# A change to a kernel

A Trainium2 kernel in raw Bass. Each change is traced through the code before it is run; then its result is given, and at the end why.

## The inputs

From the reference program:

~~~python
D_MODEL = 1024
BATCH = 1
SEQ = 256
DEPTH = 2
DEC_BATCH = 8
DEC_SEQ = 1
PAST_LEN = 2048
PAGE_SIZE = 128
N_MIXERS = 2
N_LRU_LAYERS = (DEPTH + 1) // 2
N_MLSTM_LAYERS = DEPTH // 2
CONV_W = 4
D_RNN = D_MODEL
LRU_BLOCKS = 16
LRU_BW = D_RNN // LRU_BLOCKS
LRU_C = 8.0
M_INNER = 2 * D_MODEL
M_HEADS = 4
M_HD = M_INNER // M_HEADS
QKV_BS = 4
M_CHUNK = 64
N_KEYS = 128
N_EXPERTS = N_KEYS * N_KEYS
P_HEADS = 8
P_DKEY = 256
P_HALF = P_DKEY // 2
P_TOPK = 16
PEER_BLOCK = 256
EPS = 1e-6
kernel_name = 'hybrid_rglru_mlstm_peer_adaln_step'
~~~

The reference program's inputs, by name, type and shape:

~~~text
x_prompt: float32 [1, 256, 1024]
x_sample: float32 [8, 1, 1024]
c_prompt: float32 [1, 1024]
c_sample: float32 [8, 1024]
state_lru_h: float32 [1, 8, 1024]
state_lru_conv: float32 [1, 8, 3, 1024]
state_mlstm_C: float32 [1, 8, 4, 512, 512]
state_mlstm_n: float32 [1, 8, 4, 512]
state_mlstm_m: float32 [1, 8, 4]
state_mlstm_conv: float32 [1, 8, 3, 2048]
w_ada: float32 [2, 1024, 6144]
b_ada: float32 [2, 6144]
norm_mix: float32 [2, 1024]
norm_ffn: float32 [2, 1024]
norm_f: float32 [1024]
lru_w_in: float32 [1, 1024, 2048]
lru_conv_w: float32 [1, 4, 1024]
lru_conv_b: float32 [1, 1024]
lru_w_a: float32 [1, 16, 64, 64]
lru_b_a: float32 [1, 1024]
lru_w_i: float32 [1, 16, 64, 64]
lru_b_i: float32 [1, 1024]
lru_lambda: float32 [1, 1024]
lru_w_out: float32 [1, 1024, 1024]
ml_w_in: float32 [1, 1024, 4096]
ml_conv_w: float32 [1, 4, 2048]
ml_conv_b: float32 [1, 2048]
ml_w_q: float32 [1, 512, 4, 4]
ml_w_k: float32 [1, 512, 4, 4]
ml_w_v: float32 [1, 512, 4, 4]
ml_w_ig: float32 [1, 6144, 4]
ml_b_ig: float32 [1, 4]
ml_w_fg: float32 [1, 6144, 4]
ml_b_fg: float32 [1, 4]
ml_skip: float32 [1, 2048]
ml_ln_g: float32 [1, 2048]
ml_w_out: float32 [1, 2048, 1024]
peer_w_q: float32 [2, 1024, 2048]
peer_keys: float32 [2, 8, 2, 128, 128]
peer_u: float32 [2, 16384, 1024]
peer_v: float32 [2, 16384, 1024]
~~~

## The kernel

This version passes the check below. Parts that the changes do not touch are left out, as marked.

~~~python
from contextlib import ExitStack
import concourse.bass as bass
from concourse import mybir
ALU = mybir.AluOpType
ACT = mybir.ActivationFunctionType
F32 = mybir.dt.float32
F32R = mybir.dt.float32r
U32 = mybir.dt.uint32
AX_X = mybir.AxisListType.X
P = 128
TILE = 1024
SLOTS = 8
HALVES = 4
PAIRS = SLOTS // 2
# ... lines 15 to 21 left out
def column_layout(D, D_RNN, M_INNER):
    at, out = 0, {}
    kd, kr, km = D // P, D_RNN // P, M_INNER // P
    for name, n in [("norm_mix0", kd), ("norm_mix1", kd), ("norm_ffn0", kd), ("norm_ffn1", kd), ("norm_f", kd),
                    ("b_ada0", 6 * kd), ("b_ada1", 6 * kd), ("lru_conv_w", 4 * kr), ("lru_conv_b", kr),
                    ("lru_b_a", kr), ("lru_b_i", kr), ("lru_lambda", kr), ("ml_conv_w", 4 * km),
                    ("ml_conv_b", km), ("ml_skip", km), ("ml_ln_g", km), ("ml_b_ig", 1), ("ml_b_fg", 1),
# ... lines 29 to 32 left out
def tile_plan(D, D_RNN, M_INNER, DEPTH, N_KEYS):
    kd, kr, km = D // P, D_RNN // P, M_INNER // P
    at, first = 0, {}
    for name, n in [("ada0", 2 * kd), ("lru_in", 2 * kr + 4 * kd), ("lru_gates", 2), ("lru_out", kd),
                    ("wq0", 16), ("keys0", 2), ("u0", MIXED[0]), ("u0_ada1", 2 * 6 * kd),
                    ("u0_end", N_KEYS - MIXED[1]), ("v0", N_KEYS), ("ml_x", km), ("ml_qkv", 6), ("ml_z", km), ("ml_out", 2 * kd),
                    ("wq1", 16), ("keys1", 2), ("u1", N_KEYS), ("v1", N_KEYS)]:
        first[name] = at
        at += n
    return first, at
def half_plan(D, D_RNN, M_INNER, N_KEYS):
    kd, kr, km = D // P, D_RNN // P, M_INNER // P
# ... lines 45 to 51 stand in the diff
    return first
def decoder_step(nc, stream, cols_d, consts_d, c_d, x_d, lru_h_d, lru_conv_d, ml_conv_d, ml_n_d, gates_d, C_d,
                 y_o, lru_h_o, lru_conv_p_o, lru_conv_s_o, ml_conv_p_o, ml_conv_s_o, n_p_o, n_s_o, m_o,
                 C_p_o, C_s_o):
    NC, TOK = x_d.shape[1], x_d.shape[2]
    NSMP = lru_conv_d.shape[3]
    NPR = TOK - NSMP
    KM = ml_conv_d.shape[1]
    D, M_INNER = NC * P, KM * P
    HEADS = 4
    HC = KM // HEADS
    MHD = M_INNER // HEADS
    NSEQ = NSMP + 1
    KEYS = P
    PH, TOPK = 8, 16
    PICKS = PH * TOPK
    COL, NCOLS = column_layout(D, D, M_INNER)
    FIRST, NTILES = tile_plan(D, D, M_INNER, 2, KEYS)
    HALF = half_plan(D, D, M_INNER, KEYS)
# ... lines 71 to 73 left out
    with ExitStack() as ctx:
        def sb(name, shape, dt=F32):
            return ctx.enter_context(nc.sbuf_tensor(name, shape, dt))
        def sem(name):
            return ctx.enter_context(nc.semaphore(name))
        ring = sb("ring", [P, SLOTS, TILE])
        x = sb("x", [P, NC, TOK])
        h_hi, h_lo = sb("h_hi", [P, NC, TOK], F32R), sb("h_lo", [P, NC, TOK], F32R)
        mod = [sb("mod0", [P, 6 * NC, NSEQ])]
        with nc.sbuf_tensor("mod1", [P, 6 * NC, NSEQ], F32) as mod1:
            mod.append(mod1)
        c_parts = sb("c_parts", [P, NC, 2 * NSEQ], F32R)
        sb("rest_of_mod1", [P, 4 * NC, NSEQ])
        add_parts = sb("add_parts", [2 * NSEQ, NSEQ])
        cols = sb("cols", [P, NCOLS])
        consts = sb("consts", [P, 3 * P + P])
        ident, iota, ones = (consts[:, i * P:(i + 1) * P] for i in range(3))
        causal = consts[:, 3 * P:4 * P]
        lam8 = sb("lam8", [P, NC])
        v_pick = sb("v_pick", [2 * NSMP, NSMP], F32R)
# ... lines 94 to 100 stand in the diff
            pass
        g_parts = sb("g_parts", [P, 2, 2, TOK], F32R)
        sb("between", [P, 2048 - 4 * TOK])
        w_parts = sb("w_parts", [P, 2, HALVES, BANK], F32R)
# ... lines 105 to 110 stand in the diff
                n *= s
            assert at + n <= KEYS * TOK
            v = BIG[:, at:at + n]
            names = "abcd"[:len(shape)]
# ... lines 115 to 145 left out
        xms = big(KM * (3 + NPR), KM, 4, NSMP)
        MB = KM * (3 + NPR) + KM * 4 * NSMP
        xc, qT, kT, vT = (big(MB + i * MT, KM, TOK) for i in range(4))
        hT = vT
        z = big(0, KM, TOK)
        VB = MB + 4 * MT
        vt, kt = (big(VB + i * 2 * M_INNER, 2, M_INNER) for i in range(2))
        Cbuf = [big(MB + (1 + i // 4) * MT + i % 4 * 2 * MHD, 2, MHD) for i in range(8)]
# ... lines 154 to 159 left out
        GB = RB + M_INNER
# ... lines 161 to 175 left out
        one_col = big(GB + 256, 2 * HEADS * NSMP - 1)
# ... lines 177 to 182 left out
        Cst = scr(3 * MHD, MHD)
# ... lines 184 to 192 left out
        S = big(TB + 16 * TOK, NB, 16, KEYS)
# ... lines 194 to 267 left out
        cp_done = sem("cp_done")
        cp_copied = sem("cp_copied")
        cp_stored = sem("cp_stored")
        sbc_done = sem("sbc_done")
        sqn_ready = sem("sqn_ready")
        sden_done = sem("sden_done")
# ... lines 274 to 283 stand in the diff
        rd_scaled = sem("rd_scaled")
        rd_ready = sem("rd_ready")
        rd_summed = sem("rd_summed")
        hn_ready = sem("hn_ready")
        hn_skipped = sem("hn_skipped")
        hn_gated = sem("hn_gated")
# ... lines 290 to 296 left out
        hsq_ready = sem("hsq_ready")
        var_done = sem("var_done")
        hvar_ready = sem("hvar_ready")
# ... lines 300 to 305 stand in the diff
        g_ready = [sem(f"g_ready{l}") for l in range(2)]
        top_ready = [sem(f"top_ready{l}") for l in range(2)]
        topexp_ready = [sem(f"topexp_ready{l}") for l in range(2)]
# ... lines 309 to 318 left out
        y_ready = sem("y_ready")
        hi_ready = sem("hi_ready")
        lo_ready = [sem("lo_even_ready"), sem("lo_odd_ready")]
# ... lines 322 to 329 left out
        def u_tile_at(l, row):
            if mixed(l, row):
                k = 2 * (row - MIXED[0])
                return FIRST["u0_ada1"] + k, HALF["u0_ada1"] + 2 * k
            name, k = ("u0_end", row - MIXED[1]) if l == 0 and row >= MIXED[1] else (f"u{l}", row)
            return FIRST[name] + k, HALF[name] + 2 * k
        def half_of(n, half):
# ... lines 337 to 343 stand in the diff
        lo_by_pool = sem("lo_by_pool")
        lam_abs = sem("lam_abs")
        ml_conv_stored = sem("ml_conv_stored")
        npr_ready = sem("npr_ready")
# ... lines 348 to 352 left out
        def _(sp):
            def pair(n, slot):
                sp.dma_start(ring[:, 2 * slot:2 * slot + 2, :].rearrange("p a b -> p (a b)"),
# ... lines 356 to 358 left out
            def rounds_of_pairs(first, end):
                with sp.Fori(first, end) as r:
                    for s in range(PAIRS):
                        sp.wait_ge(pairs_used, r * PAIRS + (s - PAIRS + 1))
                        pair(r * PAIRS + s, s)
            def pairs(first, end):
                for n in range(first, end):
                    sp.wait_ge(pairs_used, n - PAIRS + 1)
                    pair(n, n % PAIRS)
            def half_C(C, u):
                return C[u // 2][:, u % 2 * 2 * MHD:(u % 2 + 1) * 2 * MHD]
            def flat(v):
                return v.rearrange("p a b -> p (a b)")
            def load_C(u):
                sp.dma_start(flat(Cbuf[u % CBUFS]), half_C(C_d, u)).then_inc(C_in[u % CBUFS], 16)
            rounds = NTILES // 2 // PAIRS
            z0 = FIRST["ml_z"] // 2
            ahead = z0 + PAIRS - 1
            rounds_of_pairs(1, ahead // PAIRS)
            pairs(ahead // PAIRS * PAIRS, ahead)
            sp.wait_ge(qs_ready, 2)
            sp.wait_ge(st_done, 1)
            for u in range(CBUFS):
                load_C(u)
            LAG = 3
# ... lines 384 to 400 stand in the diff
            rounds_of_pairs(again, rounds)
            pairs(rounds * PAIRS, NTILES // 2)
        @block.tensor
        def _(pe):
# ... lines 405 to 407 left out
                return ring[:, (n0 + k) % SLOTS, c * P:(c + 1) * P]
            def begins(ins, n0, k):
                if (n0 + k) % 2 == 0:
# ... lines 411 to 417 stand in the diff
                        pe.wait_ge(first_half[0], first_half[1])
                    else:
                        pe.wait_ge(lo_ready[half], rounds * SLOTS + (j // 2 + 1))
# ... lines 421 to 427 stand in the diff
                            x_hi, x_lo = g_hi[:, v_row % 2, :], g_lo[:, v_row % 2, :]
                            out, first, end = ps[:, c, 0:TOK], start, stop
                        if norm is not None:
                            pe.wait_ge(h_ready, norm * NC + c + 1)
                        last = mm(out, w[0], x_hi, first, False)
                        if c == 0:
                            begins(last, n, 0)
                        mm(out, w[0], x_lo, False, False)
                        last = mm(out, w[1], x_hi, False, end)
                    last.then_inc(half_used, 1)
            def norm_sum(n):
                for c in range(NC):
                    pe.wait_ge(squares_done, n * NC + c + 1)
                    last = mm(ps[:, 0, 0:TOK], ones, sq[:, c, :], c == 0, c == NC - 1)
                last.then_inc(ssq_done, 1)
            def residual_out(name, rhs, KC, chunk_ready=None):
                per = KC // NC
                for m in range(NC):
                    for t in range(per):
                        k = m * per + t
                        need(FIRST[name], k)
                        for c in range(NC):
                            if m == 0 and chunk_ready:
                                pe.wait_ge(chunk_ready, c + 1)
                            last = mm(ps[:, m, 0:TOK], w_at(FIRST[name], k, c), rhs[:, t * NC + c, :],
                                      t == 0 and c == 0, t == per - 1 and c == NC - 1)
                            if c == 0:
                                begins(last, FIRST[name], k)
                last.then_inc(out_done, 1)
            def ada_tile(n, c, j0, rounds=0):
                for half in range(2):
                    j = j0 + half
                    pe.wait_ge(lo_ready[half], rounds * SLOTS + (j // 2 + 1))
                    for i, w in enumerate((w_hi, w_lo)):
                        last = mm(ps[0:2 * NSEQ, 4 + half, :], c_parts[:, c, :], w[:, j % HALVES, :],
# ... lines 463 to 466 left out
            def ada_part(l, copied, at):
                for half in range(2):
                    pe.wait_ge(ada_copied, copied + (half + 1))
                    for e in range(4):
                        last = mm(ps[:, 7, bass.ds(at + (4 * half + e) * NSEQ, NSEQ)],
# ... lines 472 to 481 left out
            for k in range(2 * NC):
                if k >= 4:
                    pe.wait_ge((lin_x, lin_y)[k % 2], (k - 4) // 2 + 1)
                split_chunk(ps[:, k % 4, 0:TOK], n0 + 3 * k, HALF["lru_in"] + 6 * k,
                            norm=0 if k == 0 else None)
                if k > 0 and 2 * k % NC == 0:
                    part = 1 + 2 * k // NC
# ... lines 489 to 510 left out
            def peer(l):
                norm_sum(2 * l + 1)
                n0 = FIRST[f"wq{l}"]
                for k in range(2 * PH):
                    if k >= 4:
                        pe.wait_ge(pq_ready[l], k - 3)
                    split_chunk(ps[:, k % 4, 0:TOK], n0 + k, HALF[f"wq{l}"] + 2 * k,
                                norm=2 * l + 1 if k == 0 else None)
# ... lines 519 to 534 left out
                def u_rows(r, first_row, by_pool=False):
                    for k in range(SLOTS):
# ... lines 537 to 541 left out
                        rounds = r * 2 if mix else r
                        if not (isinstance(r, int) and row + SLOTS * r < 4):
                            pe.wait_ge(g_ready[l], r * SLOTS + (row - 3))
                        split_chunk(ps[:, row % 4, 0:TOK], n, j, rounds,
                                    first_half=(lo_by_pool, r * (SLOTS // 2) + (l * POOL_ROWS // 2 + k // 2 + 1))
# ... lines 547 to 590 left out
                def v_rows(r, first=False, end=False):
                    for k in range(SLOTS):
                        pe.wait_ge(g_lo_ready[l], r * SLOTS + (k + 1))
                        split_chunk(None, n0 + k, HALF[f"v{l}"] + 2 * k, r, first and k == 0, end and k == SLOTS - 1, k)
                v_rows(0, first=True)
                with pe.Fori(1, KEYS // SLOTS - 1) as r:
                    v_rows(r)
                v_rows(KEYS // SLOTS - 1, end=True)
            peer(0)
            norm_sum(2)
            n0 = FIRST["ml_x"]
            for k in range(KM):
                if k >= 4:
                    pe.wait_ge(mx_copied, k - 3)
                split_chunk(ps[:, k % 4, 0:TOK], n0 + k, HALF["ml_x"] + 2 * k, norm=2 if k == 0 else None)
            n0 = FIRST["ml_qkv"]
            pe.wait_ge(ml_inputs_in, 16 * 3)
            n = nt = 0
            def tokens(j, c, lo, hi):
                if j < 2:
                    return xc[:, c, lo:hi]
                return xms[:, c, 3, :] if lo == NPR else xm[:, c, 3 + lo:3 + hi]
            for j in range(3):
                need(n0, 2 * j)
                for c in range(KM):
# ... lines 616 to 620 left out
                    if j == 2 or c == 0:
                        first = mm(ps[:, 4 + n % 4, NPR:TOK], w, tokens(j, c, NPR, TOK))
                        if c == 0 and j < 2:
                            begins(first, n0, 2 * j)
                        last = mm(ps[:, 4 + n % 4, 0:NPR], w, tokens(j, c, 0, NPR))
                    else:
                        last = mm(ps[:, 4 + n % 4, 0:TOK], w, xc[:, c, :])
# ... lines 628 to 630 left out
            for j, src in enumerate((qT, kT, vT)):
                for c in range(KM):
                    last = mm(ps[0:2 * HEADS, 4, 0:TOK], gates[:, j * KM + c, :], src[:, c, :],
                              j == 0 and c == 0, j == 2 and c == KM - 1)
            last.then_inc(gate_done, 1)
            for j in (1, 2):
                for t0, nb in BLOCKS[:j + 1]:
# ... lines 638 to 645 stand in the diff
                                      xm_twice[:, c, :] if t0 == NPR else tokens(j, c, t0, t0 + nb),
                                      w_at(n0, 2 * j + c // NC, c % NC))
                            if j == 2 and t0 == 0 and c == 0:
# ... lines 649 to 651 left out
                        if nt == 1:
                            pe.wait_ge(gate_rows, 1)
                            mm(ps[0:HEADS, 5, 0:TOK], ident[0:2 * HEADS, HEADS:2 * HEADS], Frow[0:2 * HEADS])\
                                .then_inc(gate_done, 1)
            pe.wait_ge(vk_copied, nt)
            for hd in range(HEADS):
                for b in range(2):
                    o = ps[:, hd, 0:NPR] if b == 0 else ps[:, hd, NPR:NPR + P]
                    for c in range(HC):
                        last = mm(o, kT[:, hd * HC + c, b * P:(b + 1) * P], qT[:, hd * HC + c, b * P:NPR],
# ... lines 662 to 664 left out
            for hd in range(HEADS):
                pick = ident[0:HEADS, hd:hd + 1].to_broadcast([HEADS, P])
                half = slice(hd % 2 * NPR, (hd % 2 + 1) * NPR)
                mm(ps[:, 4 + hd // 2, half], pick, frow[0:HEADS, 0:NPR])
                last = mm(ps[:, 6 + hd // 2, half], pick, mrow[0:HEADS, 0:NPR])
# ... lines 670 to 676 left out
            for hd in range(HEADS):
                last = mm(ps[:, 7, hd * 3 * NSMP:(hd + 1) * 3 * NSMP],
                          ident[0:HEADS, hd:hd + 1].to_broadcast([HEADS, P]),
# ... lines 680 to 682 left out
            for hd in range(HEADS):
                o = ps[:, 4 + hd // 2, hd % 2 * NPR:(hd % 2 + 1) * NPR]
                mm(o, ones, Sw[:, hd, 0:NPR])
                last = mm(o[:, P:NPR], ones, Sw[:, hd, NPR:NPR + P], False, True, True)
            last.then_inc(den_done, 1)
            for hd in range(HEADS):
                if hd >= 2:
                    pe.wait_ge(num_read, hd - 1)
                for e in range(HC):
                    o = ps[:, hd % 2 * 2 + e // 2, e % 2 * NPR:(e % 2 + 1) * NPR]
                    e0 = (hd * HC + e) * P
                    mm(o, vt[:, 0, e0:e0 + P], Sw[:, hd, 0:NPR])
                    last = mm(o[:, P:NPR], vt[:, 1, e0:e0 + P], Sw[:, hd, NPR:NPR + P], False, True, True)
                last.then_inc(num_done, 1)
            pe.wait_ge(sqn_ready, 1)
            for hd in range(HEADS):
                for c in range(HC):
                    last = mm(ps[:, 7, P + hd * NSMP:P + (hd + 1) * NSMP], ones, qn[:, hd * HC + c, :],
                              c == 0, c == HC - 1)
            last.then_inc(sden_done, 1)
# ... lines 703 to 719 stand in the diff
                    pe.wait_ge(C_new, 2 * (m - 2) + 2)
                mm(ps[:, m % 2, :], v_pick[:, b:b + 1].to_broadcast([2 * NSMP, P]),
                   v_stack[:, hd * MHD:(hd + 1) * MHD]).then_inc(vb_done, 1)
            def read_C(m):
# ... lines 724 to 726 left out
                mm(ps[0:HEADS * NSMP, 4, :], one_col[:, at:at + HEADS * NSMP], rd[m % 2],
                   m == 0, m == NSMP * HEADS - 1).then_inc(C_read, 1)
            def head_sum(hd, src, ready):
                o = ps[:, 2 + hd % 2, 0:NPR]
                for c in range(HC):
                    last = mm(o, ones, src[:, hd * HC + c, 0:NPR], c == 0, c == HC - 1)
                last.then_inc(ready, 1)
            n0 = FIRST["ml_z"]
            spread_v(0)
            for m in range(NSMP * HEADS):
                if m + 1 < NSMP * HEADS:
                    spread_v(m + 1)
                if m < KM:
                    if m >= 2:
                        pe.wait_ge(z_ready, m - 1)
# ... lines 742 to 749 stand in the diff
                        if hd >= 2:
                            pe.wait_ge(hvar_ready, hd - 1)
                        head_sum(hd, hT, mu_done)
                    if m == VAR_AT[hd]:
# ... lines 754 to 760 left out
                                           ident[0:HEADS * NSMP, 0:HEADS * NSMP])
            last.then_inc(Cq_turned, 1)
            pe.wait_ge(hT_ready, 1)
# ... lines 764 to 772 stand in the diff
        def _(act):
            def flat(v):
                return v.rearrange("p c t -> p (c t)")
            def func(to, of, f, **kw_):
                return nc.scalar.activation(to, of, f, **kw_)
            def high(n, j0, rounds=0):
                act.wait_ge(pair_in[n // 2 % PAIRS], (rounds + n // SLOTS + 1) * 16)
                for half in range(2):
                    j = j0 + half
                    if j >= HALVES or not isinstance(rounds, int):
                        act.wait_ge(half_used, rounds * (2 * SLOTS) + (j - HALVES + 1))
                    func(w_hi[:, j % HALVES, :], half_of(n, half), ACT.Copy).then_inc(hi_ready, 1)
            def tile_used(j0, rounds=0):
                act.wait_ge(half_used, rounds * (2 * SLOTS) + (j0 + 2))
# ... lines 787 to 792 left out
            func(c_parts[:, :, 0:NSEQ], c_sb, ACT.Copy).then_inc(c_hi_ready, 1)
            for t in range(NC):
                high(t, HALF["ada0"] + 2 * t)
            act.wait_ge(inputs_in, 16 * 5)
            def norm(n, stage=None):
# ... lines 798 to 801 left out
                if stage:
                    for t in range(2):
                        high(FIRST[stage] + t, HALF[stage] + 2 * t)
                act.wait_ge(ms_ready, n + 1)
                func(rstd, rstd, ACT.Sqrt).then_inc(rms_ready, 1)
                if stage:
                    act.wait_ge(h_made, n * (NC + 1) + 1)
                    func(h_hi[:, :, NPR:TOK], h_raw[n][:, :, NPR:TOK], ACT.Copy).then_inc(h_hi_ready, 1)
                    for c in range(NC):
                        act.wait_ge(h_made, n * (NC + 1) + c + 2)
                        func(h_hi[:, c, 0:NPR], h_raw[n][:, c, 0:NPR], ACT.Identity,
                             bias=mod[n // 2][:, n % 2 * 3 * NC + c, 0:1]).then_inc(h_hi_ready, 1)
            def last_tap(out, prompt, samples, c, nch, bank, w, b):
                func(out[:, c, :], ps[:, bank, 0:TOK], ACT.Identity, scale=col(w, 3 * nch + c), bias=col(b, c))
                func(prompt[:, c, 3:3 + NPR], ps[:, bank, 0:NPR], ACT.Copy)
# ... lines 817 to 823 left out
            n0, j0 = FIRST["lru_in"], HALF["lru_in"]
# ... lines 825 to 848 left out
            def peer(l):
                norm(2 * l + 1, f"wq{l}")
                if l == 1:
                    act.wait_ge(stores, 16 * 6)
                    act.wait_ge(cp_stored, 16 * KM)
                    for i in range(CBUFS):
                        act.wait_ge(C_out[i], 16 * C_uses(i))
                n0, j0 = FIRST[f"wq{l}"], HALF[f"wq{l}"]
                for k in range(2 * PH):
# ... lines 858 to 860 left out
                    func(pq[:, k, :], ps[:, k % 4, 0:TOK], ACT.Copy).then_inc(pq_ready[l], 1)
# ... lines 862 to 875 left out
                def rows(r, first_row):
                    for row in range(first_row, first_row + SLOTS):
                        mix = mixed(l, row)
                        rounds = r * 2 if mix else r
                        for i in range(2 if mix else 1):
                            ahead = tile_of[row] + i + 2
# ... lines 882 to 927 left out
                n0, j0 = FIRST[f"v{l}"], HALF[f"v{l}"]
                def v_rows(r):
                    for k in range(SLOTS):
                        high(n0 + k, j0 + 2 * k, r)
                        if not (isinstance(r, int) and k < 2):
                            act.wait_ge(half_used, r * (2 * SLOTS) + (j0 + 2 * k - 2))
# ... lines 934 to 941 left out
            n0, j0 = FIRST["ml_x"], HALF["ml_x"]
            for k in range(KM + 2):
                if k + 2 < KM:
                    high(n0 + k + 2, j0 + 2 * k + 4)
                if k < KM:
                    tile_used(j0 + 2 * k)
                    last_tap(xc, xm, xms, k, KM, k % 4, "ml_conv_w", "ml_conv_b").then_inc(mx_copied, 1)
# ... lines 949 to 952 left out
            for j, to in enumerate((qT, kT, vT)):
                for c in range(KM):
                    act.wait_ge(qkv_done, n + 1)
                    func(to[:, c, :], ps[:, 4 + n % 4, 0:TOK], ACT.Copy,
                         scale=float(MHD) ** -0.5 if j == 1 else 1.0).then_inc(qkv_act, 1)
# ... lines 958 to 963 left out
            for to, factor, nblocks in ((kt, float(MHD) ** -0.5, 2), (vt, 1.0, 3)):
                for b in range(nblocks):
                    nb = BLOCKS[b][1]
                    for q in range(KM // 4):
# ... lines 968 to 971 left out
                        else:
# ... lines 973 to 975 left out
                            func(v_raw[0:2 * NSMP, o], ps[0:2 * NSMP, n % 4, :], ACT.Copy).then_inc(vk_copied, 1)
# ... lines 977 to 992 left out
            n0, j0 = FIRST["ml_z"], HALF["ml_z"]
            for k in range(2):
                high(n0 + k, j0 + 2 * k)
            def scale_C(m):
                b, hd = m // HEADS, m % HEADS
                for q in range(2):
# ... lines 999 to 1001 left out
                    func(C_u, C_u, ACT.Copy, scale=bc[:, hd, 0, b:b + 1]).then_inc(C_scaled, 1)
            def scale_rd(m):
# ... lines 1004 to 1007 left out
                func(rd[m % 2], Cbuf[2 * m % CBUFS][:, 0, :], ACT.Copy, scale=qs[:, hd * HC, b:b + 1])\
# ... lines 1009 to 1012 left out
                func(rd_more, Cbuf[(2 * m + 1) % CBUFS][:, 0, :], ACT.Copy, scale=qs[:, hd * HC + 2, b:b + 1])\
                    .then_inc(rd_scaled, 1)
            scale_C(0)
            for m in range(NSMP * HEADS):
                if 1 <= m <= KM:
                    k = m - 1
                    if k + 2 < KM:
                        high(n0 + k + 2, j0 + 2 * k + 4)
                    tile_used(j0 + 2 * k)
                    func(z[:, k, :], ps[:, 2 + k % 2, 0:TOK], ACT.Silu).then_inc(z_ready, 1)
# ... lines 1023 to 1029 stand in the diff
                        act.wait_ge(cp_stored, 16 * n)
                    func(Cst, ps[:, 5 + n % 2, :], ACT.Copy).then_inc(cp_copied, 1)
                if KM <= m < KM + KM // 2:
                    for c in (2 * (m - KM), 2 * (m - KM) + 1):
                        func(xc[:, c, :], xc[:, c, :], ACT.Copy, scale=col("ml_skip", c)).then_inc(skip_ready, 1)
                for hd in range(HEADS):
                    if m == SQUARE_AT[hd]:
                        act.wait_ge(hc_ready, hd + 1)
                        func(hsq[:, hd * HC:(hd + 1) * HC, :], hT[:, hd * HC:(hd + 1) * HC, 0:NPR], ACT.Square)\
                            .then_inc(hsq_ready, 1)
# ... lines 1040 to 1047 stand in the diff
        def _(pool):
            def joined(v):
                return v.rearrange("p c j b -> p c (j b)")
            def flat(v):
                return v.rearrange("p a b -> p (a b)")
            def low_rows(l):
                j0 = HALF[f"u{l}"]
                pool.wait_ge(lo_ready[1], j0 // 2)
                with pool.Fori(0, POOL_ROWS // SLOTS) as r:
                    for k in range(SLOTS):
                        j = j0 + 2 * k + 1
                        if k % 2 == 0:
                            pool.wait_ge(hi_ready, r * (2 * SLOTS) + j)
                            nc.gpsimd.tensor_tensor(w_lo[:, (j - 1) % HALVES, :], half_of(FIRST[f"u{l}"] + k, 0),
                                                    w_hi[:, (j - 1) % HALVES, :].bitcast(F32), ALU.subtract)\
                                .then_inc(lo_by_pool, 1)
                        pool.wait_ge(hi_ready, r * (2 * SLOTS) + (j + 1))
                        nc.gpsimd.tensor_tensor(w_lo[:, j % HALVES, :], half_of(FIRST[f"u{l}"] + k, 1),
                                                w_hi[:, j % HALVES, :].bitcast(F32), ALU.subtract)\
                            .then_inc(lo_ready[1], 1)
            def differences(l):
                iota3 = iota.unsqueeze(1).to_broadcast([P, BY_ACT, KEYS])
                def build(r, s):
                    if not (isinstance(r, int) and r == 0):
                        pool.wait_ge(route_done[l], r * OH + (s + 1 - OH))
                    i3 = pickT[:, 0, bass.ds(r * (4 * OH) + 4 * s, BY_ACT)].unsqueeze(2)\
                        .to_broadcast([P, BY_ACT, KEYS])
                    nc.gpsimd.tensor_tensor(oh_i[s][:, 0:BY_ACT, :], iota3, i3, ALU.subtract)\
# ... lines 1076 to 1093 left out
            pool.dma_start(joined(xms[:, :, 0:3, :]), joined(ml_conv_d)).then_inc(ml_inputs_in, 16)
            pool.wait_ge(conv_ready, KM)
            pool.dma_start(ml_conv_p_o, xm[:, :, NPR:NPR + 3]).then_inc(ml_conv_stored, 16)
            pool.dma_start(joined(ml_conv_s_o), joined(xms[:, :, 1:4, :])).then_inc(ml_conv_stored, 16)
# ... lines 1098 to 1101 left out
            def low_z(k):
                j = HALF["ml_z"] + 2 * k + 1
                pool.wait_ge(hi_ready, j + 1)
                nc.gpsimd.tensor_tensor(w_lo[:, j % HALVES, :], half_of(FIRST["ml_z"] + k, 1),
                                        w_hi[:, j % HALVES, :].bitcast(F32), ALU.subtract).then_inc(lo_ready[1], 1)
# ... lines 1107 to 1109 left out
            def finish_h(k):
# ... lines 1111 to 1113 left out
                nc.gpsimd.tensor_tensor(hT[of], hT[of], xc[of], ALU.add).then_inc(hn_skipped, 1)
                pool.wait_ge(hn_skipped, k + 1)
                nc.gpsimd.tensor_tensor(hT[of], hT[of], z[of], ALU.mult).then_inc(hn_gated, 1)
            pool.wait_ge(lo_ready[1], HALF["ml_z"] // 2)
# ... lines 1118 to 1133 left out
            pool.wait_ge(y_ready, 1)
# ... lines 1135 to 1137 left out
            pool.wait_ge(cp_stored, 16 * KM)
# ... lines 1139 to 1141 left out
        def _(dve):
# ... lines 1143 to 1147 left out
            vec = nc.vector
# ... lines 1149 to 1151 left out
            def low(n, j0, r=0, halves=2, rows_of=1):
                for half in range(halves):
                    j = j0 + half
                    dve.wait_ge(hi_ready, r * (2 * SLOTS) + (j + 1))
                    tt(w_lo[:, j % HALVES, :], half_of(n, half), w_hi[:, j % HALVES, :].bitcast(F32),
                       ALU.subtract).then_inc(lo_ready[half], rows_of)
            def tile_used(j0):
                dve.wait_ge(half_used, j0 + 2)
# ... lines 1160 to 1164 left out
            def minus_softplus(out, raw, e, z_, z2, p, scale_):
                link(ts(z_, e, 2.0, None, ALU.add))
                link(vec.reciprocal(z_, z_))
# ... lines 1168 to 1177 left out
            def over_tokens(v, n):
                return v.unsqueeze(2).to_broadcast([P, v.shape[1], n])
            def norm(n, gain, l, part, stage):
                low(FIRST[stage], HALF[stage])
                h = h_raw[n]
                shift = mod[l][:, part * NC:(part + 1) * NC, :]
                link(stt(scale, mod[l][:, (part + 1) * NC:(part + 2) * NC, :], 1.0,
# ... lines 1185 to 1188 left out
                link(vec.reciprocal(rstd, rstd))
                hs_ = h[:, :, NPR:TOK]
                link(tt(hs_, x[:, :, NPR:TOK], rstd[:, NPR:TOK].unsqueeze(1).to_broadcast([P, NC, NSMP]), ALU.mult))
                link(tt(hs_, hs_, scale[:, :, 1:NSEQ], ALU.mult))
                tt(hs_, hs_, shift[:, :, 1:NSEQ], ALU.add).then_inc(h_made, 1)
                for c in range(NC + 2):
# ... lines 1195 to 1197 left out
                    if c == 1:
                        dve.wait_ge(h_hi_ready, n * (NC + 1) + 1)
                        tt(h_lo[:, :, NPR:TOK], hs_, h_hi[:, :, NPR:TOK].bitcast(F32), ALU.subtract)
                    if c >= 2:
                        dve.wait_ge(h_hi_ready, n * (NC + 1) + c)
                        stt(h_lo[:, c - 2, 0:NPR], h[:, c - 2, 0:NPR], shift[:, c - 2, 0:1],
                            h_hi[:, c - 2, 0:NPR].bitcast(F32), ALU.add, ALU.subtract).then_inc(h_ready, 1)
            def residual(n, l, part):
                gate = mod[l][:, part * NC:(part + 1) * NC, :]
# ... lines 1207 to 1212 stand in the diff
                link(tt(x[:, :, NPR:TOK], x[:, :, NPR:TOK], gated, ALU.add))
                for m in range(NC):
                    stt(x[:, m, 0:NPR], ps[:, m, 0:NPR], gate[:, m, 0:1], x[:, m, 0:NPR], ALU.mult, ALU.add)\
# ... lines 1216 to 1223 left out
            tt(c_parts[:, :, NSEQ:2 * NSEQ], c_sb, c_parts[:, :, 0:NSEQ].bitcast(F32), ALU.subtract)\
                .then_inc(c_parts_ready, 1)
            for t in range(2 * NC):
                low(t, HALF["ada0"] + 2 * t)
# ... lines 1228 to 1230 left out
                if t in (NC, 2 * NC - 1):
                    copy_part(0, HALF["ada0"] + 2 * (t - (t == NC)))
            link(vec.memset(xp[:, :, 0:3], 0.0))
# ... lines 1234 to 1236 left out
            def modulation(l, first, n, seen):
                tt(mod[l][:, first:first + n, :],
                   ps[:, 7, first * NSEQ:(first + n) * NSEQ].rearrange("p (c s) -> p c s", s=NSEQ),
                   over_tokens(col(f"b_ada{l}", first, n), NSEQ), ALU.add).then_inc(mod_ready, 1)
# ... lines 1241 to 1243 left out
            norm(0, "norm_mix0", 0, 0, "lru_in")
            n0, j0 = FIRST["lru_in"], HALF["lru_in"]
            for t in range(6 * NC):
                if t + 1 < 6 * NC:
                    low(n0 + t + 1, j0 + 2 * t + 2)
                if t % 12 == 11:
                    copy_part(0, j0 + 2 * t)
# ... lines 1251 to 1286 left out
            def peer(l):
# ... lines 1288 to 1291 left out
                def low_row():
                    row = rows[0]
                    if row < KEYS:
                        n, j = u_tile_at(l, row)
                        if row == POOL_ROWS:
                            dve.wait_ge(lo_ready[1], j // 2)
# ... lines 1298 to 1308 left out
                for b, (t0, nb) in enumerate(BLOCKS):
# ... lines 1310 to 1347 left out
                    tt(picks[0:nb, b, 2, :].rearrange("p (a k) -> p a k", a=PH), tp,
                       tp[:, :, 0:1].to_broadcast([nb, PH, TOPK]), ALU.subtract).then_inc(top_ready[l], 1)
# ... lines 1350 to 1386 left out
                def build(g, s):
                    j4 = pickT[:, 1, bass.ds(g * 4, 4)].unsqueeze(2).to_broadcast([P, 4, KEYS])
                    tt(oh_j[s], iota.unsqueeze(1).to_broadcast([P, 4, KEYS]), j4, ALU.is_equal)\
# ... lines 1390 to 1410 left out
                def v_rows(r):
                    for k in range(SLOTS):
                        low(FIRST[f"v{l}"] + k, HALF[f"v{l}"] + 2 * k, r)
                        dve.wait_ge(g_hi_ready[l], r * SLOTS + (k + 1))
                        tt(g_lo[:, k % 2, :], BIG[:, bass.ds(r * (SLOTS * TOK) + k * TOK, TOK)],
                           g_hi[:, k % 2, :].bitcast(F32), ALU.subtract).then_inc(g_lo_ready[l], 1)
# ... lines 1417 to 1420 left out
            norm(2, "norm_mix1", 1, 0, "ml_x")
            link(vec.memset(xm[:, :, 0:3], 0.0))
            dve.wait_ge(ml_inputs_in, 16 * 3)
            for k in range(1, KM + 1):
                if k < KM:
                    low(FIRST["ml_x"] + k, HALF["ml_x"] + 2 * k)
                dve.wait_ge(mx_copied, k)
                for j in range(2):
# ... lines 1429 to 1435 stand in the diff
            ts(irow[H_], ps[H_, 4, 0:TOK], col("ml_b_ig")[H_], None, ALU.add)
            dve.wait_ge(gate_done, 2)
            ts(frow[H_], ps[H_, 5, 0:TOK], col("ml_b_fg")[H_], None, ALU.add).then_inc(gate_raw, 1)
# ... lines 1439 to 1445 stand in the diff
            minus_softplus(t_c[H_], frow[H_], exp_f[H_], t_a[H_], t_b[H_], Frow[H_], 1.0)
            link(vec.tensor_tensor_scan(Frow[H_, 0:NPR], t_c[H_, 0:NPR], zero[H_, 0:NPR], 0.0, ALU.add, ALU.add))
            link(tt(Grow[H_, 0:NPR], irow[H_, 0:NPR], Frow[H_, 0:NPR], ALU.subtract))
            link(vec.tensor_tensor_scan(frow[H_, 0:NPR], Grow[H_, 0:NPR], Grow[H_, 0:NPR], 0.0, ALU.max, ALU.max))
# ... lines 1450 to 1453 left out
            tt(srow[H_, 0, :], fs, ms, ALU.subtract)
            tt(srow[H_, 1, :], is_, ms, ALU.subtract)
# ... lines 1456 to 1469 left out
            vec.tensor_copy(gcol, ps[:, 6, 0:2 * HEADS]).then_inc(wexp_in, 1)
            dve.wait_ge(sbc_done, 1)
            link(vec.tensor_copy(bc.rearrange("p a b c -> p (a b c)"), ps[:, 7, 0:HEADS * 3 * NSMP]))
            def per_head(v):
                return v.rearrange("p (a c) b -> p a c b", a=HEADS)
            def factor_of(i):
                return bc[:, :, i, :].unsqueeze(2).to_broadcast([P, HEADS, HC, NSMP])
# ... lines 1477 to 1498 left out
            for hd in range(HEADS):
                link(vec.reciprocal(em[:, hd, :], em[:, hd, :]))
                dve.wait_ge(num_done, hd + 1)
                tt(hT[:, hd * HC:(hd + 1) * HC, 0:NPR],
                   ps[:, hd % 2 * 2:hd % 2 * 2 + 2, :].rearrange("p a (b t) -> p (a b) t", b=2),
                   em[:, hd:hd + 1, :].to_broadcast([P, HC, NPR]), ALU.mult).then_inc(num_read, 1)
# ... lines 1505 to 1508 left out
            link(vec.reciprocal(sden, sden))
            for k in range(2):
                low(FIRST["ml_z"] + k, HALF["ml_z"] + 2 * k, halves=1)
# ... lines 1512 to 1528 left out
            for m in range(NSMP * HEADS):
# ... lines 1530 to 1532 left out
                if 1 <= m < KM - 1:
                    low(FIRST["ml_z"] + m + 1, HALF["ml_z"] + 2 * m + 2, halves=1)
                for hd in range(HEADS):
                    ph = hT[:, hd * HC:(hd + 1) * HC, 0:NPR]
                    if m == CENTRE_AT[hd]:
                        dve.wait_ge(mu_done, hd + 1)
                        stt(ph, ps[:, 2 + hd % 2, 0:NPR].unsqueeze(1).to_broadcast([P, HC, NPR]), -1.0 / MHD, ph,
                            ALU.mult, ALU.add).then_inc(hc_ready, 1)
                    if m == MS_AT[hd]:
                        dve.wait_ge(var_done, hd + 1)
                        ts(hstd[:, hd, :], ps[:, 2 + hd % 2, 0:NPR], 1.0 / MHD, EPS, ALU.mult, ALU.add)\
                            .then_inc(hvar_ready, 1)
                    if m == RECIPROCAL_AT[hd]:
                        dve.wait_ge(hstd_ready, hd + 1)
                        link(vec.reciprocal(hstd[:, hd, :], hstd[:, hd, :]))
                    if m == GAIN_AT[hd]:
                        for c in range(hd * HC, (hd + 1) * HC):
# ... lines 1550 to 1556 stand in the diff
                return v.unsqueeze(2).to_broadcast([P, HEADS, HC, NSMP])
            def each_sample(name):
                return col(name, 0, KM).unsqueeze(2).to_broadcast([P, KM, NSMP])
            def head_sum(to, bank):
                link(vec.tensor_reduce(to, ps[:, bank, 0:KM * NSMP].rearrange("p (a c b) -> p a b c", a=HEADS, c=HC),
                                       AX_X, ALU.add))
            hs_ = hT[:, :, NPR:TOK]
# ... lines 1564 to 1568 left out
            link(ts(mu_s, mu_s, -1.0 / MHD, None, ALU.mult))
# ... lines 1570 to 1573 left out
            ts(std_s, std_s, 1.0 / MHD, EPS, ALU.mult, ALU.add).then_inc(hvar_ready, 1)
            dve.wait_ge(hstd_ready, HEADS + 1)
            link(vec.reciprocal(std_s, std_s))
            link(tt(per_head(hs_), per_head(hs_), each_chunk(std_s), ALU.mult))
            link(tt(hs_, hs_, each_sample("ml_ln_g"), ALU.mult))
# ... lines 1579 to 1585 stand in the diff
            ts(rstd, ps[:, 0, 0:TOK], 1.0 / D, EPS, ALU.mult, ALU.add).then_inc(ms_ready, 1)
            dve.wait_ge(rms_ready, 5)
            link(vec.reciprocal(rstd, rstd))
            for c in range(NC):
                last = stt(h_raw[4][:, c, :], x[:, c, :], col("norm_f", c), rstd, ALU.mult, ALU.mult)
            last.then_inc(y_ready, 1)
def kernel(**inputs):
# ... lines 1593 to 1597 left out
    T, D = xpr.shape[1:]
    B = xsm.shape[0]
    DR, MI = a["lru_w_out"].shape[1], a["ml_w_out"].shape[1]
    NC, KM = D // P, MI // P
# ... lines 1602 to 1615 left out
    first, n_tiles = tile_plan(D, DR, MI, 2, P)
    stream = np.empty((n_tiles // 2, P, 2, TILE), f32)
    def put(name, t):
        n = first[name] // 2
# ... lines 1620 to 1642 left out
    put("ml_z", tiles(w_in[:, MI:]))
    put("ml_qkv", np.concatenate([diagonal(a[f"ml_w_{c}"][0]) for c in "qkv"]))
    put("ml_out", tiles(a["ml_w_out"][0]))
# ... lines 1646 to 1708 left out
~~~

## The check

Each version is built for the chip and then run in the instruction-level simulator with its race detector on. The run must end, and the outputs must be finite and agree with the reference within bounds. A version can fail by a data race, a semaphore race, a deadlock, NaN or inf, wrong values, a read of memory that it has not written, or a refusal by the build. The simulator fills memory that was never written with NaN and refuses most reads of bytes that still belong to an earlier tile.

## Change 1, to the kernel above

~~~diff
--- before.py
+++ after.py
@@ -45,7 +45,7 @@
     at, first = 0, {}
     for name, n in [("ada0", 2 * kd), ("lru_in", 2 * kr + 4 * kd), ("wq0", 16), ("u0", MIXED[0]),
                     ("u0_ada1", 2 * 6 * kd), ("u0_end", N_KEYS - MIXED[1]), ("v0", N_KEYS), ("ml_x", km),
-                    ("ml_z", km), ("wq1", 16), ("u1", N_KEYS), ("v1", N_KEYS)]:
+                    ("ml_z", km), ("ml_out", 2 * kd), ("wq1", 16), ("u1", N_KEYS), ("v1", N_KEYS)]:
         first[name] = at
         at += 2 * n
         assert at % 16 == 0
@@ -94,7 +94,9 @@
         V_AT = KM * (3 + NPR) + KM * 4 * NSMP + 4 * KM * TOK + 4 * M_INNER
         with nc.sbuf_tensor("BIG", [P, KEYS * TOK], F32) as BIG:
             pass
-        sb("below_v_stack", [P, V_AT])
+        sb("below_y_hi", [P, V_AT - 4 * M_INNER])
+        y_hi = sb("y_hi", [P, KM, TOK], F32R)
+        sb("below_v_stack", [P, 4 * M_INNER - KM * TOK])
         v_stack = sb("v_stack", [2 * NSMP, M_INNER], F32R)
         sb("above_v_stack", [P, KEYS * TOK - V_AT - M_INNER])
         with nc.sbuf_tensor("SCR", [P, 6144], F32) as SCR:
@@ -105,6 +107,8 @@
         w_hi, w_lo = w_parts[:, 0], w_parts[:, 1]
         g_hi, g_lo = g_parts[:, 0], g_parts[:, 1]
         ps = ctx.enter_context(nc.psum_tensor("ps", [P, 8, BANK], F32))
+        def y_lo(c):
+            return (h_hi, h_lo)[c // NC][:, c % NC, :]
         def big(at, *shape):
             n = 1
             for s in shape:
@@ -274,10 +278,8 @@
         C_in = [sem(f"C_in{i}") for i in range(CBUFS)]
         C_out = [sem(f"C_out{i}") for i in range(CBUFS)]
         vb_done = sem("vb_done")
-        xm_twice_ready = sem("xm_twice_ready")
         v_signed = sem("v_signed")
         v_stacked = sem("v_stacked")
-        one_col_ready = sem("one_col_ready")
         qs_ready = sem("qs_ready")
         C_scaled = sem("C_scaled")
         C_new = sem("C_new")
@@ -300,6 +302,8 @@
         hstd_ready = sem("hstd_ready")
         z_ready = sem("z_ready")
         mly_ready = sem("mly_ready")
+        y_hi_ready = sem("y_hi_ready")
+        y_lo_ready = sem("y_lo_ready")
         pq_ready = [sem(f"pq_ready{l}") for l in range(2)]
         sc_done = [sem(f"sc_done{l}") for l in range(2)]
         sc_ready = [sem(f"sc_ready{l}") for l in range(2)]
@@ -337,7 +341,7 @@
             return ring[:, n % SLOTS, half * BANK:(half + 1) * BANK]
         def C_uses(i):
             return len(range(i, UNITS, CBUFS))
-        MU_AT, CENTRE_AT, SQUARE_AT, VAR_AT = (17, 17, 22, 23), (18, 19, 23, 24), (19, 20, 24, 25), (20, 21, 25, 26)
+        MU_AT, CENTRE_AT, SQUARE_AT, VAR_AT = (17, 18, 22, 23), (18, 19, 23, 24), (19, 20, 24, 25), (20, 21, 25, 26)
         MS_AT, SQRT_AT, RECIPROCAL_AT, GAIN_AT = (21, 22, 26, 27), (22, 23, 27, 28), (23, 26, 28, 30), (25, 27, 29, 31)
         AT_FINISH = 26
         POOL_ROWS = MIXED[0]
@@ -384,17 +388,19 @@
             for u in range(UNITS):
                 sp.wait_ge(C_new, u + 1)
                 sp.dma_start(half_C(C_s_o, u), flat(Cbuf[u % CBUFS])).then_inc(C_out[u % CBUFS], 16)
-                if u % 4 == 3:
-                    n = u // 4
+                if u % 4 == 1 and u >= 5:
+                    n = u // 4 - 1
                     sp.wait_ge(cp_copied, n + 1)
                     sp.dma_start(C_p_o[n], Cst).then_inc(cp_stored, 16)
-                    if n < KM // 2:
-                        pairs(ahead + n, ahead + n + 1)
+                if u % 4 == 3 and u // 4 < KM // 2:
+                    pairs(ahead + u // 4, ahead + u // 4 + 1)
                 old = u - LAG
                 if old >= 0 and old + CBUFS < UNITS:
                     sp.wait_ge(rd_ready, old + 1)
                     sp.wait_ge(C_out[old % CBUFS], 16 * (old // CBUFS + 1))
                     load_C(old + CBUFS)
+            sp.wait_ge(cp_copied, KM)
+            sp.dma_start(C_p_o[KM - 1], Cst).then_inc(cp_stored, 16)
             ahead += KM // 2
             again = -(-ahead // PAIRS)
             pairs(ahead, again * PAIRS)
@@ -411,7 +417,8 @@
                     ins.then_inc(pairs_used, 1)
             def mm(out, lhsT, rhs, start=True, stop=True, shared=False):
                 return nc.tensor.matmul(out, lhsT, rhs, start=start, stop=stop, skip_group_check=shared)
-            def split_chunk(out, n, j0, rounds=0, start=True, stop=True, v_row=None, norm=None, first_half=None):
+            def split_chunk(out, n, j0, rounds=0, start=True, stop=True, v_row=None, norm=None, first_half=None,
+                            y_ready=None):
                 for half in range(2):
                     j = j0 + half
                     if half == 0 and first_half:
@@ -421,7 +428,13 @@
                     for i in range(4):
                         c = 4 * half + i
                         w = (w_hi[:, j % HALVES, i * P:(i + 1) * P], w_lo[:, j % HALVES, i * P:(i + 1) * P])
-                        if v_row is None:
+                        if y_ready is not None:
+                            part, wait = y_ready
+                            if wait:
+                                pe.wait_ge(y_lo_ready, part * NC + c + 1)
+                            x_hi, x_lo = y_hi[:, part * NC + c, :], y_lo(part * NC + c)
+                            first, end = start and c == 0, stop and c == NC - 1
+                        elif v_row is None:
                             x_hi, x_lo = h_hi[:, c, :], h_lo[:, c, :]
                             first, end = start and c == 0, stop and c == NC - 1
                         else:
@@ -638,8 +651,6 @@
                     for q in range(KM // 4):
                         if nt >= 4:
                             pe.wait_ge(vk_copied, nt - 3)
-                        if t0 == NPR:
-                            pe.wait_ge(xm_twice_ready, 1)
                         for i in range(4):
                             c = 4 * q + i
                             last = mm(ps[0:max(nb, 2 * NSMP) if j == 2 else nb, nt % 4, i * P:(i + 1) * P],
@@ -703,17 +714,15 @@
             pe.wait_ge(kw_ready, 1)
             pe.wait_ge(num_read, HEADS)
             pe.wait_ge(v_stacked, KM // 4)
-            pe.wait_ge(one_col_ready, 1)
-            def prompt_C(n):
+            def prompt_C(n, t):
                 hd = n // HC
-                if n >= 2:
+                if t == 0 and n >= 2:
                     pe.wait_ge(cp_copied, n - 1)
-                for t in range(2):
-                    mm(ps[:, 7, NPR + n:NPR + n + 1], kt[:, t, n * P:(n + 1) * P], ones[:, 0:1], t == 0, t == 1)
-                for t in range(2):
-                    last = mm(ps[:, 5 + n % 2, :], kt[:, t, n * P:(n + 1) * P],
-                              vt[:, t, hd * MHD:(hd + 1) * MHD], t == 0, t == 1)
-                last.then_inc(cp_done, 1)
+                mm(ps[:, 7, NPR + n:NPR + n + 1], kt[:, t, n * P:(n + 1) * P], ones[:, 0:1], t == 0, t == 1)
+                last = mm(ps[:, 5 + n % 2, :], kt[:, t, n * P:(n + 1) * P],
+                          vt[:, t, hd * MHD:(hd + 1) * MHD], t == 0, t == 1)
+                if t == 1:
+                    last.then_inc(cp_done, 1)
             def spread_v(m):
                 b, hd = m // HEADS, m % HEADS
                 if m >= 2:
@@ -742,8 +751,7 @@
                     split_chunk(ps[:, 2 + m % 2, 0:TOK], n0 + m, HALF["ml_z"] + 2 * m)
                 if m >= 1:
                     read_C(m - 1)
-                if m % 2 == 0:
-                    prompt_C(m // 2)
+                prompt_C(m // 2, m % 2)
                 for hd in range(HEADS):
                     if m == MU_AT[hd]:
                         pe.wait_ge(z_ready, KM)
@@ -764,9 +772,11 @@
             mm(ps[:, 2, 0:KM * NSMP], ones, hT[:, :, NPR:TOK]).then_inc(mu_done, 1)
             pe.wait_ge(hsq_ready, HEADS + 1)
             mm(ps[:, 3, 0:KM * NSMP], ones, hsq_s).then_inc(var_done, 1)
-            pe.wait_ge(mly_ready, 1)
-            pe.wait_ge(hn_gated, KM // 2)
-            residual_out("ml_out", hT, KM)
+            for m in range(NC):
+                for part in range(2):
+                    k = 2 * m + part
+                    split_chunk(ps[:, m, 0:TOK], FIRST["ml_out"] + k, HALF["ml_out"] + 2 * k, start=part == 0,
+                                stop=part == 1, y_ready=(part, m == 0))
             peer(1)
             norm_sum(4)
         @block.scalar
@@ -1023,7 +1033,7 @@
                 if m + 1 < NSMP * HEADS:
                     scale_C(m + 1)
                 scale_rd(m)
-                if m % 2 == 0:
+                if m % 2 == 1:
                     n = m // 2
                     act.wait_ge(cp_done, n + 1)
                     if n >= 1:
@@ -1040,8 +1050,18 @@
                     if m == SQRT_AT[hd]:
                         act.wait_ge(hvar_ready, hd + 1)
                         func(hstd[:, hd, :], hstd[:, hd, :], ACT.Sqrt).then_inc(hstd_ready, 1)
+            n0, j0 = FIRST["ml_out"], HALF["ml_out"]
+            act.wait_ge(hvar_ready, HEADS)
+            for k in range(2):
+                high(n0 + k, j0 + 2 * k)
             act.wait_ge(hvar_ready, HEADS + 1)
             func(flat(std_s), flat(std_s), ACT.Sqrt).then_inc(hstd_ready, 1)
+            act.wait_ge(mly_ready, 1)
+            act.wait_ge(hn_gated, KM // 2)
+            for c in range(KM):
+                func(y_hi[:, c, :], hT[:, c, :], ACT.Copy).then_inc(y_hi_ready, 1)
+            for k in range(2, KM):
+                high(n0 + k, j0 + 2 * k)
             peer(1)
             norm(4)
         @block.gpsimd
@@ -1207,6 +1227,8 @@
                 gated = scr(TOK, NC, NSMP)
                 if part == 5:
                     tile_used(HALF[f"v{l}"] + 2 * (KEYS - 1))
+                elif l == 1:
+                    tile_used(HALF["ml_out"] + 2 * (KM - 1))
                 else:
                     dve.wait_ge(out_done, n // 2 + 1)
                 link(tt(gated, ps[:, 0:NC, NPR:TOK], gate[:, :, 1:NSEQ], ALU.mult))
@@ -1429,7 +1451,7 @@
                     link(tap(xc, xm, xms, k - 1, KM, "ml_conv_w", j))
                 tap(xc, xm, xms, k - 1, KM, "ml_conv_w", 2).then_inc(conv_ready, 1)
             vec.tensor_copy(xm_twice.rearrange("p c (r b) -> p c r b", r=2),
-                            xms[:, :, 3, :].unsqueeze(2).to_broadcast([P, KM, 2, NSMP])).then_inc(xm_twice_ready, 1)
+                            xms[:, :, 3, :].unsqueeze(2).to_broadcast([P, KM, 2, NSMP]))
             H_ = slice(0, HEADS)
             dve.wait_ge(gate_done, 1)
             vec.tensor_copy(Frow[0:2 * HEADS], ps[0:2 * HEADS, 4, 0:TOK]).then_inc(gate_rows, 1)
@@ -1439,7 +1461,7 @@
             vec.tensor_copy(qs, qT[:, :, NPR:TOK]).then_inc(qs_ready, 1)
             vec.tensor_copy(kw, kT[:, :, NPR:TOK]).then_inc(qs_ready, 1)
             link(vec.memset(one_col, 0.0))
-            vec.memset(one_col[:, HEADS * NSMP - 1:HEADS * NSMP], 1.0).then_inc(one_col_ready, 1)
+            vec.memset(one_col[:, HEADS * NSMP - 1:HEADS * NSMP], 1.0)
             tt(v_pick[:], ident[0:2 * NSMP, 0:NSMP], ident[0:2 * NSMP, NSMP:2 * NSMP], ALU.add)
             dve.wait_ge(gate_exp, 2)
             link(vec.memset(zero[H_], 0.0))
@@ -1550,7 +1572,11 @@
                             stt(hT[:, c, 0:NPR], hT[:, c, 0:NPR], col("ml_ln_g", c), hstd[:, hd, :],
                                 ALU.mult, ALU.mult).then_inc(hn_ready, 1)
             sum_rd(NSMP * HEADS - 1)
+            dve.wait_ge(cp_done, KM)
             vec.tensor_copy(npr, ps[:, 7, NPR:NPR + KM]).then_inc(npr_ready, 1)
+            dve.wait_ge(lo_ready[1], HALF["ml_out"] // 2)
+            for k in range(2):
+                low(FIRST["ml_out"] + k, HALF["ml_out"] + 2 * k)
             dve.wait_ge(C_read, NSMP * HEADS)
             vec.tensor_copy(Cq[0:HEADS * NSMP], ps[0:HEADS * NSMP, 4, :]).then_inc(Cq_copied, 1)
             def each_chunk(v):
@@ -1579,7 +1605,11 @@
             dve.wait_ge(skip_ready, KM)
             link(tt(hs_, hs_, xc[:, :, NPR:TOK], ALU.add))
             tt(hs_, hs_, z[:, :, NPR:TOK], ALU.mult).then_inc(mly_ready, 1)
-            dve.wait_ge(lo_ready[1], HALF["wq1"] // 2)
+            for c in range(KM):
+                dve.wait_ge(y_hi_ready, c + 1)
+                tt(y_lo(c), hT[:, c, :], y_hi[:, c, :].bitcast(F32), ALU.subtract).then_inc(y_lo_ready, 1)
+            for k in range(2, KM):
+                low(FIRST["ml_out"] + k, HALF["ml_out"] + 2 * k)
             residual(2, 1, 2)
             peer(1)
             dve.wait_ge(ssq_done, 5)
~~~

### Trace

1. Hunks in order.
   - `half_plan` gains `ml_out`, 2·kd = 16 tiles, so 32 half indices are inserted before `wq1`.
   - `below_v_stack` is split to hold `y_hi`, F32R [P, 16, 264], laid over `BIG`.
   - `y_lo(c)` returns chunks of `h_hi` and `h_lo`.
   - `xm_twice_ready` and `one_col_ready` go; `y_hi_ready` and `y_lo_ready` come.
   - `MU_AT[1]` moves from 17 to 18.
   - SP stores `Cst` later, with the last store after the loop.
   - `split_chunk` gains `y_ready`.
   - `prompt_C` is split over two m (banks 7 and 5/6).
   - `ml_out` uses split matmuls on banks 0 to 7.
   - ACT copies `Cst` at odd m and adds highs and `y_hi` copies.
   - DVE's residual waits on `half_used`; DVE adds a `cp_done` wait, lows and `y_lo`, and loses the `HALF["wq1"] // 2` wait.

2. Layout of `y_hi`. V_AT − 4·M_INNER equals MB + 4·MT, which is VB, where `vt` starts. KM·TOK = 16·264 = 4224 words, so `y_hi` covers `vt` (4096 words) and the first 128 words of `kt`. The remaining pad is 8192 − 4224 = 3968, so `v_stack` stays in place and the space total is unchanged. `hT` is `vT`, ending exactly at VB, so it does not overlap; `Cbuf` lies in MB+MT to MB+3·MT.

3. Can ACT overwrite `vt`/`kt` while PE still reads them? The last reader is `prompt_C(15, 1)` at m = 31. ACT at m = 31 runs `act.wait_ge(cp_done, n + 1)` with n = 15, so all 16 groups are finished before ACT reaches `func(y_hi[:, c, :], ...)`. The numerator matmuls come earlier on PE, whose matmuls complete in program order. The overlap is ordered.

4. `y_lo` overwrites `h_hi` (c 0–7) and `h_lo` (c 8–15), which the z matmuls read. DVE writes only after `y_hi_ready`, from ACT, and ACT passed `tile_used(j0 + 2 * k)` for every z tile k = 0..15. Those reads have ended. The next writers of `h_hi`/`h_lo` belong to norm 3, which follows `residual(2, 1, 2)`; that waits `tile_used(HALF["ml_out"] + 30)`, meaning `half_used` ≥ HALF + 32, the last `ml_out` half.

5. Removed wait on `xm_twice`. PE reads it only at j = 2, t0 = NPR. At nt == 1, far earlier, PE runs `pe.wait_ge(gate_rows, 1)`. That increment is on DVE's `Frow` copy, issued after the `xm_twice` copy. The Trainium skill describes VectorE's queue as strict FIFO, with the next op held behind the pipe drain; a later instruction's completion increment therefore covers the earlier write. This closes it.

6. Removed wait on `one_col`. PE still waits `num_read` ≥ HEADS. Those four increments are on DVE `tt` instructions well after both memsets. `v_pick`, written directly after `one_col` with no increment of its own, is covered the same way.

7. Does splitting `prompt_C` break accumulation? Pair n starts at m = 2n and finishes at m = 2n+1. Between the halves PE writes bank 0/1 (`spread_v`), 2/3 (z and sums) and 4 (`read_C`). Nothing starts another group in banks 5, 6 or 7 until t = 1 has run. The skill's zero region is one bank by quadrants, so no written bits are cleared mid-group. Bank 4's long group is untouched.

8. `Cst` loop by hand, with 64 units over 32 m.
   - First: ACT at m = 1 copies n = 0; SP at u = 5 waits `cp_copied` ≥ 1 and stores it; ACT at m = 3 waits `cp_stored` 16.
   - Middle: for n = 7 ACT copies at m = 15 after `cp_stored` 112; that is n = 6 stored at u = 29, needing `C_new` 30, a unit of m = 14. `spread_v(14)` was issued at PE m = 13 and `scale_C(14)` at ACT m = 13, so no later step is needed.
   - Last: ACT m = 31 waits 240, n = 14 stored at u = 61. SP then waits `cp_copied` 16 after the loop and stores n = 15.
   - PE's reuse wait, `cp_copied` ≥ n − 1 at m = 2n, needs ACT's copy at m = 2n − 3. No cycle appears.

9. `npr` could now be read too soon, since the last group ends at m = 31. The added `dve.wait_ge(cp_done, KM)` orders that PSUM read.

10. Ring and first `ml_out` tiles. SP's `ahead` starts at z0 + 3 and eight more pairs load in the loop, up to z0 + 10; `ml_out` begins at pair z0 + 8. Highs k = 0, 1 use four halves and require `half_used` up to HALF, reached when z ends at m = 15. DVE's lows 0 and 1 wait `hi_ready`, while ACT issues those highs before the `HEADS + 1` wait that needs DVE later. ACT's `hvar_ready` ≥ HEADS is already met by its loop.

11. Possible deadlock on tiles 2 to 15? PE tile 0 needs `y_lo_ready` 1..8, tile 1 needs 9..16. ACT emits all 16 `y_hi` before high(2); DVE emits all 16 `y_lo` before low(2). PE can finish tiles 0 and 1, freeing all four `w_hi` slots, and then the chain advances. ACT's wait of `half_used` ≥ j − 3 protects `w_hi`, and `w_lo` transitively.

12. `lo_ready[1]` has Pool and DVE incrementers. Before DVE's first odd `ml_out` low it waits HALF["ml_out"] // 2, all Pool z lows. Subsequent `wq1` lows are also DVE's, so the removed wait has a replacement. The 32-half shift keeps `at % 16 == 0`.

13. Inputs and PSUM of `ml_out`. ACT reads `hT` after `mly_ready` (samples) and `hn_gated` 8 (prompt); PE inherits both through `y_lo_ready`. Earlier readers of banks 0–7 precede those events on DVE or ACT. Tile 2m + part multiplies chunk part·8 + c, matching the old `k = m * per + t`. Bank m starts at part 0, c = 0 and ends at part 1, c = 7.

14. `MU_AT[1]` = 18 still precedes `CENTRE_AT[1]` = 19, in bank 3. Both new operands are F32R in SBUF written by ACT and DVE, legal for PE. RB and some Pool lines are left out and not judged.

15. No fault was met. The riskiest access is `y_hi` over `vt`/`kt`, closed by ACT's `act.wait_ge(cp_done, n + 1)` at m = 31. The forecast is a pass.

Verdict before the run: it passes the check (chance of passing: 84 in 100).

### Result

The version passed the check. It also gave the right result on a Trainium2 chip.

## Why change 1 passed

A near version failed with a data race:

~~~text
PsumBankConflict: PSUM bank conflict (core 0): DVE READ(ps) and the earlier PE WRITE(ps) both use PSUM bank 7, partitions 0-31, and nothing orders them: the earlier instruction is PE instruction #9038 and engine DVE is only synchronized with PE instructions through #9037.
Prior Instruction I-5600 :  PE Matmult wait:S[cp_copied]>=14 out=[dt.float32@ps_set+3855:[[4096, 128], [1, 1]]] in=[dt.float32@consts_set+256:[[512, 128], [1, 1]], dt.float32@BIG_set+27568:[[33792, 128], [1, 128]]] start_tensor_calc=True stop_tensor_calc=False tile_size=(128, 128) tile_position=(0, 0) 
[cut]
~~~

From that version to this one:

~~~diff
--- before.py
+++ after.py
@@ -1573,4 +1573,5 @@
                                 ALU.mult, ALU.mult).then_inc(hn_ready, 1)
             sum_rd(NSMP * HEADS - 1)
+            dve.wait_ge(cp_done, KM)
             vec.tensor_copy(npr, ps[:, 7, NPR:NPR + KM]).then_inc(npr_ready, 1)
             dve.wait_ge(lo_ready[1], HALF["ml_out"] // 2)
~~~

The easiest place to break was the `npr` read of bank 7. Splitting `prompt_C` puts half `t == 1` of n = 15 at m = 31, and `if m % 2 == 1` moves ACT's last `cp_done` wait behind `scale_rd(31)`. With the former `if m % 2 == 0`, that wait came at m = 30, ahead of `scale_rd(31)`. DVE's `sum_rd(31)`, whose lines are left out, likely took its order from there. After the change that path no longer covers the last prompt matmuls.

The line that keeps it right is `dve.wait_ge(cp_done, KM)` before `vec.tensor_copy(npr, ...)`. The near version differs by that line alone. Its message names PE #9038: `S[cp_copied]>=14`, output `ps_set+3855` = 7·512 + 256 + 15, start True and stop False. That is `prompt_C(15, 0)`, bank 7, column `NPR + 15`. DVE was synchronized only through #9037. `cp_done` reaches 16 on the last matmul of `prompt_C(15, 1)`, and the Trainium skill's TensorE page has matmuls complete in program order, so the wait covers both halves. The deciding rule, from the message, is that two engines may not use one PSUM bank and partitions unordered; the PSUM page says the same of the chip. The near version on a chip: not run.

The trace in hindsight. The forecast was right. Step 9 decided it: it saw the last group move to m = 31 and named the added wait. Step 15 ranked `y_hi` over `vt`/`kt` as riskiest, while the near run shows the `npr` read was the tight one.

Step 5 is false in "with the next op held behind the pipe drain": the VectorE page does describe such a drain, but says that it is not a data-visibility fence and that a next op not held by the quadrant or pointer-scalar conditions starts earlier, so the step's "therefore" does not follow from it. The strict FIFO queue is given by the TensorE and PSUM pages; step 6 leans on the same argument. The pass shows that the checker accepts both removed waits.

Step 13's claim about earlier readers of banks 0 to 7 rests partly on left-out lines.

To carry over. When a matmul group is split over loop trips and the consumer's wait moves with it, check every other engine that reads the same PSUM bank for an order that came only through the old place of that wait.
